# A change to a kernel

A Trainium2 kernel in Tile. Each change is traced through the code before it is run; then its result is given, and at the end why.

## The inputs

From the reference program:

~~~python
D_MODEL = 2048
BATCH = 1
SEQ = 256
DEPTH = 2
N_A_LAYERS = DEPTH // 2
N_B_LAYERS = DEPTH - N_A_LAYERS
RMS_EPS = 1e-6
ROPE_BASE = 10000.0
RET_HEADS = 8
RET_QK_DIM = D_MODEL // RET_HEADS
RET_V_DIM = 2 * D_MODEL // RET_HEADS
RET_CHUNK = 128
MLA_HEADS = D_MODEL // 128
MLA_NOPE_DIM = 128
MLA_ROPE_DIM = 64
MLA_V_DIM = 128
MLA_KV_RANK = 512
MLA_Q_RANK = 3 * MLA_KV_RANK
ATTN_BLOCK = 128
D_FF = 4 * D_MODEL
kernel_name = "yoco_retention_mla_hybrid"
_drawn_inputs = setup_inputs
def setup_inputs(seed: int = 0) -> dict:
    key = jax.random.key(seed)
    ks = jax.random.split(key, 24)
    f32 = jnp.float32
    out_gain = (2.0 * DEPTH) ** -0.5
    def w(k, shape, fan_in, gain=1.0):
        return jax.random.normal(k, shape, f32) * (gain * fan_in ** -0.5)
    def g(k, shape):
        return 1.0 + 0.02 * jax.random.normal(k, shape, f32)
    nA, nB = N_A_LAYERS, N_B_LAYERS
    ret_in_width = 2 * RET_HEADS * RET_QK_DIM + 2 * RET_HEADS * RET_V_DIM
    x = jax.random.normal(ks[0], (BATCH, SEQ, D_MODEL), f32)
    offset = jax.random.randint(ks[1], (BATCH, 1), 0, 1024, dtype=jnp.int32)
    positions = offset + jnp.arange(SEQ, dtype=jnp.int32)[None, :]
    return {
        "x": x,
        "positions": positions,
        "norm_mix": g(ks[2], (DEPTH, D_MODEL)),
        "norm_mlp": g(ks[3], (DEPTH, D_MODEL)),
        "ret_w_in": w(ks[4], (nA, D_MODEL, ret_in_width), D_MODEL),
        "ret_w_out": w(ks[5], (nA, RET_HEADS * RET_V_DIM, D_MODEL), RET_HEADS * RET_V_DIM, out_gain),
        "kv_norm_in": g(ks[6], (D_MODEL,)),
        "mla_w_kv_down": w(ks[7], (D_MODEL, MLA_KV_RANK + MLA_ROPE_DIM), D_MODEL),
        "mla_kv_norm": g(ks[8], (MLA_KV_RANK,)),
        "mla_w_kv_up": w(ks[9], (MLA_KV_RANK, MLA_HEADS * (MLA_NOPE_DIM + MLA_V_DIM)), MLA_KV_RANK),
        "mla_k_nope_norm": g(ks[10], (MLA_NOPE_DIM,)),
        "mla_k_pe_norm": g(ks[11], (MLA_ROPE_DIM,)),
        "mla_w_dq": w(ks[12], (nB, D_MODEL, MLA_Q_RANK), D_MODEL),
        "mla_q_norm": g(ks[13], (nB, MLA_Q_RANK)),
        "mla_w_uq": w(ks[14], (nB, MLA_Q_RANK, MLA_HEADS * (MLA_NOPE_DIM + MLA_ROPE_DIM)), MLA_Q_RANK),
        "mla_q_nope_norm": g(ks[15], (nB, MLA_NOPE_DIM)),
        "mla_q_pe_norm": g(ks[16], (nB, MLA_ROPE_DIM)),
        "mla_w_o": w(ks[17], (nB, MLA_HEADS * MLA_V_DIM, D_MODEL), MLA_HEADS * MLA_V_DIM, out_gain),
        "mlp_w1": w(ks[18], (DEPTH, D_MODEL, D_FF), D_MODEL),
        "mlp_w2": w(ks[19], (DEPTH, D_FF, D_MODEL), D_FF, out_gain),
    }
def setup_inputs(seed=0):
    import zlib
    import numpy as np
    out = dict(_drawn_inputs(seed))
    spreads = {}
    factors = {'norm_mix': 4.4,
     'norm_mlp': 3.551,
     'kv_norm_in': 8.0,
     'mla_kv_norm': 8.0,
     'mla_k_nope_norm': 8.0,
     'mla_k_pe_norm': 8.0,
     'mla_q_norm': 8.0,
     'mla_q_nope_norm': 8.0,
     'mla_q_pe_norm': 8.0}
    for name, (base, spread) in spreads.items():
        noise = np.random.default_rng([zlib.crc32(name.encode()), seed]).standard_normal(out[name].shape)
        drawn = base * np.exp(spread * noise) if base else spread * noise
        out[name] = jnp.asarray(drawn.astype(out[name].dtype))
    for name, factor in factors.items():
        out[name] = (out[name] * factor).astype(out[name].dtype)
    return out
~~~

## The kernel

This version passes the check below. Parts that the changes do not touch are left out, as marked.

~~~python
import itertools
import math
from contextlib import ExitStack
import numpy as np
import concourse.bass as bass
import concourse.tile as tile
from concourse import mybir
from concourse._compat import with_exitstack
F32 = mybir.dt.float32
F32R = mybir.dt.float32r
BF16 = mybir.dt.bfloat16
I32 = mybir.dt.int32
AF = mybir.ActivationFunctionType
ALU = mybir.AluOpType
AX = mybir.AxisListType
PSUM = bass.MemoryType.PSUM
P = 128
NT = 2
S = NT * P
D = 2048
KD = D // P
NB = 4
EPS = 1e-6
RH, RDK, RDV = 8, 256, 512
NOPE, ROPE, MV, KVR, QR = 128, 64, 128, 512, 1536
KV_NBS, Q_NB = (320, 256), 384
GROUPS = (4, 4, 4, 4)
SEVEN = (3, 5, 7)
PI = math.pi
G_MIX0, G_MLP0, G_KV, G_MIX1, G_MLP1 = 0, 16, 32, 48, 64
G_CKV, G_CQ, G_KN, G_QN, G_ALL = 80, 84, 96, 97, 98
C_INVR, C_INVM, C_MASK, C_ID, C_ALL = 0, 128, 160, 544, 672
MAGIC = 1.5 * 2.0**23
MAGIC_HI = 1.5 * 2.0**35
# ... lines 35 to 39 left out
@with_exitstack
def yoco(ctx: ExitStack, tc: tile.TileContext, a):
    nc = tc.nc
    pool = ctx.enter_context(tc.tile_pool(name="sb", bufs=1))
    psum = ctx.enter_context(tc.tile_pool(name="ps", bufs=1, space=PSUM))
    def f2k(shape, name, dtype=F32):
        return pool.tile([P, *shape], dtype, tag="f2k", bufs=14, name=name)
    def small(w, name):
        return pool.tile([P, w], F32, tag="small", bufs=36, name=name)
    def shaped(t, shape):
        v = t[:, : math.prod(shape)]
        return v.rearrange("p (a b) -> p a b", a=shape[0]) if len(shape) == 2 else v
    def bank(tag, shape, name):
        t = psum.tile([P, 512], F32, tag=tag, bufs=4 if tag == "acc" else 2, name=name)
        return shaped(t, shape)
    def two_banks(name):
        return psum.tile([P, 2, 512], F32, tag="at", bufs=1, name=name)
    def act_tile(name, dtype=F32R):
        return pool.tile([P, 2, 2, S], dtype, tag="act", bufs=24, name=name)
    queue = []
    clock, count = [0], itertools.count()
    def later(n, fn):
        queue.append((clock[0] + n, next(count), fn))
    def run_first():
        i = min(range(len(queue)), key=lambda i: queue[i][:2])
        due, _, fn = queue.pop(i)
        fn()
    def tick():
        clock[0] += 1
        while queue and min(q[0] for q in queue) <= clock[0]:
            run_first()
    def need(items, n):
        while len(items) < n:
            run_first()
    gains = pool.tile([P, G_ALL], F32, name="gains")
    cst = pool.tile([P, C_ALL], F32, name="cst")
    pos_i = pool.tile([P, NT], I32, name="pos_i")
    gpe = pool.tile([P, 2 * ROPE], F32, name="gpe")
    nc.scalar.dma_start(gains, a["gains"])
    ident = cst[:, C_ID : C_ID + P]
    mask = cst[:, C_MASK : C_MASK + 3 * P]
    neg_half = pool.tile([P, 16], F32, name="neg_half")
    nc.gpsimd.memset(neg_half, -0.5)
    warm = small(1, "warm")
    nc.scalar.copy(warm, neg_half[:, 0:1])
    nc.gpsimd.dma_start(pos_i, a["pos"])
    nc.gpsimd.dma_start(cst[:, :C_MASK], a["cst"][:, :C_MASK])
    dram = ctx.enter_context(tc.tile_pool(name="dr", bufs=1, space=bass.MemoryType.DRAM))
    x_home = [[dram.tile([P, 512], F32, name=f"xh_{t}_{b}") for b in range(NB)] for t in range(NT)]
    x = [[None] * NB for t in range(NT)]
    def x_tiles(home, name):
        for b in range(NB):
            both = act_tile(f"x_{name}{b}", F32)
            for t in range(NT):
                x[t][b] = both[:, t].rearrange("p i s -> p (i s)")
                nc.gpsimd.dma_start(x[t][b], home(t, b))
    def gain(col):
        return gains[:, col : col + 1]
    def rstd(total, n, w, name):
        m = small(w, f"{name}_m")
        nc.gpsimd.tensor_scalar(m, total, 1.0 / n, EPS, op0=ALU.mult, op1=ALU.add)
        r = small(w, f"{name}_r")
        nc.gpsimd.tensor_tensor(r, m, neg_half[:, :w], op=ALU.pow)
        return r
    def rstds(total, sizes, name):
        w = total.free_size()
        m, r = small(w, f"{name}_m"), small(w, f"{name}_r")
        view = m.rearrange("p (t i h) -> p t i h", t=NT, i=len(sizes))
        for i, n in enumerate(sizes):
            nc.vector.tensor_scalar(view[:, :, i], total[:, :, i], 1.0 / n, EPS, op0=ALU.mult, op1=ALU.add)
        nc.gpsimd.tensor_tensor(r, m, neg_half[:, :w], op=ALU.pow)
        return r.rearrange("p (t i h) -> p t i h", t=NT, i=len(sizes))
    def square_sum(src, acc, name):
        junk = pool.tile([P, 512], BF16, tag="junk", bufs=2, name=f"{name}_sq")
        nc.scalar.activation(junk[:, : src.free_size()], src, AF.Square, accum_out=acc)
    def split(h, l, src, scale=None):
        if scale is None:
            nc.scalar.copy(h, src)
            nc.vector.tensor_tensor(l, src, h.bitcast(F32), op=ALU.subtract)
        else:
            nc.scalar.activation(h, src, AF.Copy, scale=scale)
            nc.vector.scalar_tensor_tensor(
                l, src, scale, h.bitcast(F32), op0=ALU.mult, op1=ALU.subtract
            )
    def split_act(v, src, scales=(None, None)):
        if scales == (None, None):
            split(v[:, :, 0], v[:, :, 1], src)
        else:
            for j in range(2):
                split(v[:, j, 0], v[:, j, 1], src[:, j], scales[j])
    def transposed(srcs, name):
        tp = bank("tp", [2, S], name)
        for j in range(2):
            for t in range(NT):
                nc.tensor.transpose(tp[:, j, t * P : (t + 1) * P], srcs(t, j), ident)
        return tp
    def stream(w, chunk, cols, name, use, done=None, before=None):
        raw = pool.tile([P, 2048], F32, tag="raw", bufs=3, name=f"{name}_raw")
# ... lines 138 to 140 left out
        for half in range(2):
            wh = pool.tile([P, 1024], F32R, tag="wh", bufs=5, name=f"{name}_wh{half}")
            wl = pool.tile([P, 1024], F32R, tag="wl", bufs=5, name=f"{name}_wl{half}")
# ... lines 144 to 159 left out
        tick()
    def piece(w, chunk, acc, act, g, nk, nb, name, before=None, done=None):
        if before is None:
            need(act, 2 * g + 2)
        def use(half, wh, wl):
            for j in range(2):
                k = g * 4 + half * 2 + j
# ... lines 167 to 175 left out
        )
    def gemm_t(w, chunk0, act, nk, name, done):
        acc = accs(512, name)
        n = nk // 8
        for g in range(n):
            need(act, 4 * g + 4)
            def use(half, wh, wl):
                for j in range(4):
                    k = g * 8 + half * 4 + j
                    a = act[k // 2][:, k % 2]
                    for f in range(2):
                        cols = slice(j * 256 + f * P, j * 256 + (f + 1) * P)
                        def low():
                            nc.tensor.matmul(acc[f][:, 0:S], wl[:, cols], a[:, 0], start=False, stop=False)
                        if k > 0:
                            low()
                        nc.tensor.matmul(
                            acc[f], wh[:, cols], a.rearrange("p i s -> p (i s)"), start=k == 0, stop=k == nk - 1
                        )
                        if k == 0:
                            low()
            stream(w, chunk0 + g, 2048, f"{name}{g}", use, (lambda: done(acc)) if g == n - 1 else None)
    def quad(w, chunk, x, mm, name):
        raw = pool.tile([P, 2048], F32, tag="raw", bufs=3, name=f"{name}_raw")
        nc.sync.dma_start(raw, w[chunk])
        v, more = x
        def a(t, k):
            return [v[:, k, i, t * P : (t + 1) * P] for i in range(2)]
        def s(n):
            return [more[:, n // 2, i, n % 2 * P : (n % 2 + 1) * P] for i in range(2)]
        def parts(src, n, part):
            wh = pool.tile([P, 1024], F32R, tag="wh", bufs=5, name=f"{name}_wh{part}")
            wl = pool.tile([P, 1024], F32R, tag="wl", bufs=5, name=f"{name}_wl{part}")
            split(wh[:, : n * 512], wl[:, : n * 512], src)
            return [[i[:, j * 512 : (j + 1) * 512] for i in (wh, wl)] for j in range(n)]
        if more is None:
            b11, b22 = parts(raw[:, 0:1024], 2, 0)
            mm("c11", a(0, 0), b11)
            mm("c21", a(1, 0), b11)
            mm("c12", a(0, 1), b22)
            mm("c22", a(1, 1), b22)
            b12, b21 = parts(raw[:, 1024:], 2, 1)
            mm("c12", a(0, 0), b12)
            mm("c22", a(1, 0), b12)
            mm("c11", a(0, 1), b21)
            mm("c21", a(1, 1), b21)
            return
        b11, b22 = parts(raw[:, 0:1024], 2, 0)
        u = [pool.tile([P, 2, 512], F32, tag="us", bufs=2, name=f"{name}_u{i}") for i in range(2)]
        nc.vector.tensor_tensor(
            u[0], raw[:, 0:1024].rearrange("p (i n) -> p i n", i=2),
            raw[:, 1024:1536].unsqueeze(1).to_broadcast([P, 2, 512]), op=ALU.add,
        )
        nc.vector.tensor_tensor(u[1][:, 0], u[0][:, 0], raw[:, 512:1024], op=ALU.add)
        nc.vector.tensor_tensor(u[1][:, 1], u[1][:, 0], raw[:, 1536:], op=ALU.add)
        mm("p1", a(0, 0), b11)
        mm("c12", s(3), b22)
        (b21,) = parts(raw[:, 1536:], 1, 1)
        mm("c11", a(0, 1), b21)
        u2, u4 = parts(u[1].rearrange("p i n -> p (i n)"), 2, 2)
        mm("c21", a(1, 1), u4)
        mm("p6", s(2), u2)
        u1, u3 = parts(u[0].rearrange("p i n -> p (i n)"), 2, 3)
        mm("p5", s(1), u1)
        mm("p7", s(0), u3)
    def gemm_pair(w, chunk0, act, kinds, name, done):
        made = {}
        total, count = {}, {}
        for seven in kinds:
            for key in ("c11", "c12", "c21"):
                total[key] = total.get(key, 0) + (1 if seven else 2)
            for key in ("p1", "p5", "p6", "p7") if seven else ("c22", "c22"):
                total[key] = total.get(key, 0) + 1
        def get(key):
            if key not in made:
                if key in ("p6", "p7"):
                    both = two_banks(f"{name}_p67")
                    made["p6"], made["p7"] = both[:, 0], both[:, 1]
                else:
                    made[key] = bank("tp" if key[0] == "p" else "acc", [512], f"{name}_{key}")
            return made[key]
        def mm(key, lhs, rhs):
            dst, n = get(key), count.get(key, 0)
            count[key] = n + 1
            (ah, al), (bh, bl) = lhs, rhs
            nc.tensor.matmul(dst, ah, bh, start=n == 0, stop=False)
            nc.tensor.matmul(dst, ah, bl, start=False, stop=False)
            nc.tensor.matmul(dst, al, bh, start=False, stop=n == total[key] - 1)
        for i in range(len(kinds)):
            need(act, i + 1)
            quad(w, chunk0 + i, act[i], mm, f"{name}{i}")
            if i == len(kinds) - 1:
                queue.append((clock[0] + 1, -1, lambda: pair_out(made, name, done)))
            tick()
    def pair_out(c, name, done):
        o = {}
        for key in ("c22", "c12", "c11", "c21", "p1", "p5"):
            o[key] = f2k([512], f"{name}_{key}")
            nc.scalar.copy(o[key], c[key])
        v, u = (f2k([512], f"{name}_{i}") for i in "vu")
        nc.vector.tensor_tensor(v, c["p6"], o["p1"], op=ALU.add)
        nc.vector.tensor_tensor(u, c["p7"], v, op=ALU.add)
        def rest():
            nc.vector.tensor_tensor(v, o["p5"], v, op=ALU.subtract)
            nc.vector.tensor_tensor(o["p5"], o["p5"], u, op=ALU.subtract)
            done([[(o["c11"], o["p1"]), (o["c12"], v)], [(o["c21"], u), (o["c22"], o["p5"])]])
        later(1, rest)
    def summed(c):
        for row in c:
            for block in row:
                nc.vector.tensor_tensor(block[0], block[0], block[1], op=ALU.add)
        return [[block[0] for block in row] for row in c]
    def with_sums(blocks, name):
        blocks = blocks.rearrange("p j (t n) -> p (j t) n", t=NT)
        sums = f2k([4, P], f"{name}_sum")
        nc.vector.tensor_tensor(sums[:, 0:2], blocks[:, 0:2], blocks[:, 1:4:2], op=ALU.subtract)
        nc.vector.tensor_tensor(sums[:, 2], sums[:, 1], blocks[:, 0], op=ALU.subtract)
        nc.vector.tensor_tensor(sums[:, 3], blocks[:, 2], sums[:, 2], op=ALU.add)
        more = act_tile(f"{name}_more")
        split_act(more, sums.rearrange("p (j t) n -> p j (t n)", j=2))
        return more
    def accs(nb, name):
        return [bank("acc", [nb], f"{name}_acc{t}") for t in range(NT)]
    def gemm(w, chunk0, act, nk, nb, name, done, before=None):
        acc = accs(nb, name)
        n = nk // 4
        for g in range(n - 1):
            piece(w, chunk0 + g, acc, act, g, nk, nb, name, before)
        last_piece(w, chunk0, acc, act, nk, nb, name, done, before)
    def last_piece(w, chunk0, acc, act, nk, nb, name, done, before=None):
        g = nk // 4 - 1
        piece(w, chunk0 + g, acc, act, g, nk, nb, name, before, done)
    def gemm_blocks(w, chunk_of, act, nk, name, done):
        n = nk // 4
        first = [accs(512, f"{name}{b}") for b in range(2)]
        for b in range(2):
            for g in range(n - 1):
                piece(w, chunk_of(b) + g, first[b], act, g, nk, 512, f"{name}{b}")
        for b in range(2):
            last_piece(w, chunk_of(b), first[b], act, nk, 512, f"{name}{b}", lambda acc, b=b: done(b, acc))
        for b in range(2, NB):
            gemm(w, chunk_of(b), act, nk, 512, f"{name}{b}", lambda acc, b=b: done(b, acc))
    def x_block_t(blocks, b, g0s, outs, name, sums):
        for k2 in range(2):
# ... lines 320 to 322 left out
            for g0, out in zip(g0s, outs):
# ... lines 324 to 334 left out
                else:
                    split_act(v, tp, scales)
                    out.append((v, None))
    def x_rstd(ss, name):
        r = []
        for t in range(NT):
# ... lines 341 to 343 left out
        return r
    def add_to_x(acc, b, ss, name):
        for t in range(NT):
            for part in acc[t] if isinstance(acc[t], tuple) else (acc[t],):
                nc.vector.tensor_tensor(x[t][b], part, x[t][b], op=ALU.add)
            if ss is not None:
                square_sum(x[t][b], ss[t][:, b : b + 1], f"{name}_{t}{b}")
    def into_next(ss, g0s, outs, r, name, sums=False):
        def done(b, acc):
            add_to_x(acc, b, ss, name)
            blocks = [x[t][b] for t in range(NT)]
            for t in range(NT):
                nc.gpsimd.dma_start(x_home[t][b], blocks[t])
            later(1, lambda: x_block_t(blocks, b, g0s, outs, name, sums))
            if b == NB - 1:
                r.extend(x_rstd(ss, name))
        return done
    c1, c2, c3 = _pi_parts()
    pos_f = pool.tile([P, NT], F32, name="pos_f")
    def sincos(inv, w, name):
        n = NT * w
        ang = f2k([NT, w], f"{name}_ang")
        for t in range(NT):
            nc.gpsimd.tensor_scalar(ang[:, t], inv, pos_f[:, t : t + 1], None, op0=ALU.mult)
        flat = ang.rearrange("p t w -> p (t w)")
        k = f2k([2, n], f"{name}_k")
        for i in range(2):
            nc.gpsimd.tensor_scalar(k[:, i], flat, 1 / (2 * PI), 0.25 * i, op0=ALU.mult, op1=ALU.add)
        nc.gpsimd.tensor_scalar(k, k, MAGIC, -MAGIC, op0=ALU.add, op1=ALU.add)
        kh = f2k([2, n], f"{name}_kh")
        nc.gpsimd.tensor_scalar(kh, k, MAGIC_HI, -MAGIC_HI, op0=ALU.add, op1=ALU.add)
        kl = f2k([2, n], f"{name}_kl")
        nc.gpsimd.tensor_tensor(kl, k, kh, op=ALU.subtract)
        r = f2k([2, n], f"{name}_rr")
        both = flat.unsqueeze(1).to_broadcast([P, 2, n])
        part = f2k([2, n], f"{name}_part")
        def less(dst, src, kk, c):
            nc.gpsimd.tensor_scalar(part, kk, c, None, op0=ALU.mult)
            nc.gpsimd.tensor_tensor(dst, src, part, op=ALU.subtract)
        less(r, both, kh, c1)
        for kk, c in ((kl, c1), (kh, c2), (kl, c2), (k, c3)):
            less(r, r, kk, c)
        nc.gpsimd.tensor_scalar(r[:, 1], r[:, 1], PI / 2, None, op0=ALU.add)
        nc.gpsimd.tensor_scalar(k, r, 1 / (2 * PI), MAGIC, op0=ALU.mult, op1=ALU.add)
        nc.gpsimd.tensor_scalar(k, k, -MAGIC, None, op0=ALU.add)
        for c in (c1, c2 + c3):
            less(r, r, k, c)
        lim = 3.1415925
        nc.gpsimd.tensor_scalar(r, r, lim, -lim, op0=ALU.min, op1=ALU.max)
        def finish():
            sc = f2k([2, NT, w], f"{name}_sc")
            nc.scalar.activation(sc.rearrange("p i t w -> p i (t w)"), r, AF.Sin)
            return sc
        return finish
    scale = (NOPE + ROPE) ** -0.5
    rope_tab = pool.tile([P, 2, S], F32, tag="us", bufs=2, name="rope_tab")
    pe_tabs = [[pool.tile([P, 2, ROPE], F32, name=f"petab{t}{i}") for i in range(2)] for t in range(NT)]
    gqn = pool.tile([P, 1], F32, name="gqn")
    def mla_tables():
        sm = mla_sc[0]()
        for t in range(NT):
            for i, s in ((0, 1.0), (1, scale)):
                tab = pe_tabs[t][i]
                g = gpe[:, i * ROPE : (i + 1) * ROPE]
                for half in range(2):
                    cols = slice(half * 32, half * 32 + 32)
                    other = slice(32 - half * 32, 64 - half * 32)
                    nc.vector.scalar_tensor_tensor(
                        tab[:, 0, cols], sm[:, 1, t], s, g[:, cols], op0=ALU.mult, op1=ALU.mult
                    )
                    nc.vector.scalar_tensor_tensor(
                        tab[:, 1, cols], sm[:, 0, t], s * (2 * half - 1), g[:, other], op0=ALU.mult, op1=ALU.mult
                    )
    def ret_tables():
        nc.vector.tensor_copy(pos_f, pos_i)
        ret_sc.append(sincos(cst[:, C_INVR : C_INVR + 128], 128, "tr"))
    def scale_tables():
        r0.extend(x_rstd(ss0, "n0"))
        sc = ret_sc[0]()
        scaled = f2k([2, NT, P], "tr_scaled")
        for t in range(NT):
            nc.vector.tensor_scalar(scaled[:, :, t], sc[:, :, t], r0[t], None, op0=ALU.mult)
        def turn():
            nc.scalar.copy(rope_tab, transposed(lambda t, j: scaled[:, j, t], "tr_tp"))
        later(1, turn)
    act0, r0, y_act, ret_sc, mla_sc = [], [], [], [], []
    def first_inputs(c):
        t = f2k([2, S], f"x0t_{c}")
        nc.sync.dma_start(t, a["xt"][:, 2 * c : 2 * c + 2, :])
        v = act_tile(f"a0_{c}")
        split_act(v, t, [gain(G_MIX0 + 2 * c + j) for j in range(2)])
        act0.append(v)
    ss0 = [small(NB, f"ss0_{t}") for t in range(NT)]
    def x_in(t, b):
        return a["x"][t * P : (t + 1) * P, b * 512 : (b + 1) * 512]
    def load_x(b):
        for t in range(NT):
            x0 = f2k([512], f"x0_{t}{b}")
            nc.sync.dma_start(x0, x_in(t, b))
            square_sum(x0, ss0[t][:, b : b + 1], f"n0_{t}{b}")
    def start(half):
        first_inputs(half)
        if half == 0:
            ret_tables()
        if half == 7:
            nc.sync.dma_start(cst[:, C_MASK:], a["cst"][:, C_MASK:])
            nc.sync.dma_start(gpe, a["gpe"])
            for b in range(NB):
                later(2 + b, lambda b=b: load_x(b))
            later(5, scale_tables)
            later(12, lambda: mla_sc.append(sincos(cst[:, C_INVM : C_INVM + 32], 32, "tm")))
            later(20, mla_tables)
    def ret_rope(acc, out, name, wait):
        u = f2k([2, S], f"{name}_u")
        for i in range(2):
            nc.scalar.copy(u[:, i], acc[i][:, S:])
            nc.vector.tensor_tensor(u[:, i], acc[i][:, 0:S], u[:, i], op=ALU.add)
        def rotate():
            q = f2k([2, S], f"{name}_q")
            v = f2k([2, S], f"{name}_v")
            cos = rope_tab[:, 1].unsqueeze(1).to_broadcast([P, 2, S])
            nc.vector.tensor_tensor(q, u, cos, op=ALU.mult)
            for i in range(2):
                nc.vector.tensor_tensor(v[:, i], u[:, 1 - i], rope_tab[:, 0], op=ALU.mult)
            nc.vector.tensor_tensor(q[:, 0], q[:, 0], v[:, 0], op=ALU.subtract)
            nc.vector.tensor_tensor(q[:, 1], q[:, 1], v[:, 1], op=ALU.add)
            out.append(q)
        later(wait, rotate)
    def ret_scores(h, qk, out):
        dec = f2k([S], f"dec{h}")
        nc.sync.dma_start(dec, a["decay"][h])
        def go():
            q, k = qk
            sc = bank("tp", [3 * P], f"sc{h}")
            for m in range(NT):
                dst = sc[:, m * S : m * S + S - m * P]
                for j in range(2):
                    nc.tensor.matmul(dst, k[:, j, m * P : (m + 1) * P], q[:, j, m * P : S], start=j == 0, stop=j == 1)
            st = f2k([3 * P], f"st{h}")
            nc.vector.tensor_tensor(st[:, 0:S], sc[:, 0:S], dec, op=ALU.mult)
            nc.vector.tensor_tensor(st[:, S:], sc[:, S:], dec[:, 0:P], op=ALU.mult)
            sh = f2k([3 * P], f"sh{h}", F32R)
            sl = f2k([3 * P], f"sl{h}", F32R)
            split(sh, sl, st)
            out.extend((sh, sl))
        return go
    def ret_out(h, s, v, gate):
        o = two_banks(f"o{h}")
        ys = []
        for t in range(NT):
            for m in range(t + 1):
                lo = m * S + (t - m) * P
                sh, sl = (i[:, lo : lo + P] for i in s)
                vh, vl = v[m]
                nc.tensor.matmul(o[:, t], sh, vh, start=m == 0, stop=False)
                nc.tensor.matmul(o[:, t], sh, vl, start=False, stop=False)
                nc.tensor.matmul(o[:, t], sl, vh, start=False, stop=m == t)
        for t in range(NT):
            so = small(1, f"so{h}{t}")
            square_sum(o[:, t], so, f"o{h}{t}")
            ro = rstd(so, RDV, 1, f"o{h}{t}")
            y = f2k([512], f"y{h}{t}")
            nc.vector.scalar_tensor_tensor(y, o[:, t], ro, gate[t], op0=ALU.mult, op1=ALU.mult)
            ys.append(y)
        def turn():
            for k2 in range(2):
                tp = transposed(lambda t, j: ys[t][:, (2 * k2 + j) * P : (2 * k2 + j + 1) * P], f"ytp{h}{k2}")
                yt = act_tile(f"y{h}{k2}")
                split_act(yt, tp)
                y_act.append(yt)
        later(2, turn)
    for h in range(RH):
        qk, gate, v, s = [], [], [], []
        wait = 7 if h == 0 else 0
        def gated(acc, h=h, gate=gate, wait=wait):
            src = acc
            if wait:
                src = [f2k([512], f"gate_raw{t}") for t in range(NT)]
                for t in range(NT):
                    nc.scalar.copy(src[t], acc[t])
            def silu():
                for t in range(NT):
                    g = f2k([512], f"gate{h}{t}")
                    nc.scalar.activation(g, src[t], AF.Silu, scale=r0[t])
                    gate.append(g)
            later(wait, silu)
        def valued(acc, h=h, v=v, s=s, gate=gate):
            for t in range(NT):
                vh = f2k([512], f"vh{h}{t}", F32R)
                vl = f2k([512], f"vl{h}{t}", F32R)
                split(vh, vl, acc[t], r0[t])
                v.append((vh, vl))
            later(1, lambda: ret_out(h, s, v, gate))
        def keyed(acc, h=h, qk=qk, s=s, wait=wait):
            ret_rope(acc, qk, f"rk{h}", max(wait - 4, 0))
            later(max(wait - 4, 0) + 1, ret_scores(h, qk, s))
        gemm(a["ret_w_gv"], h * 4, act0, KD, 512, f"rg{h}", gated, None if h else start)
        gemm_t(
            a["ret_w_qk"], h * 2, act0, KD, f"rq{h}",
            lambda acc, h=h, qk=qk, wait=wait: ret_rope(acc, qk, f"rq{h}", max(wait - 2, 0)),
        )
        gemm_t(a["ret_w_qk"], (RH + h) * 2, act0, KD, f"rk{h}", keyed)
        gemm(a["ret_w_gv"], (RH + h) * 4, act0, KD, 512, f"rv{h}", valued)
    ss = [small(NB, f"ss1_{t}") for t in range(NT)]
    act, r = [], []
    x_tiles(x_in, "ro")
    gemm_blocks(
        a["ret_w_out"], lambda b: b * 8, y_act, 32, "ro", into_next(ss, [G_MLP0], [act], r, "n1", True)
    )
    def mlp(layer, act, r, done):
        w1, w2 = a[f"mlp_w1_{layer}"], a[f"mlp_w2_{layer}"]
        f0 = 0
        for gi, nf in enumerate(GROUPS):
            hid, blocks = [], []
            kinds = [i in SEVEN for i in range(2 * nf)]
            last = gi == len(GROUPS) - 1
            def up(c, p, hid=hid, blocks=blocks):
                need(r, NT)
                c = summed(c)
                for t in range(NT):
                    for i in range(2):
                        nc.scalar.activation(c[t][i], c[t][i], AF.Relu, scale=r[t])
                def turn(i):
                    for q in (2 * i, 2 * i + 1):
                        name = f"hid{layer}_{p}{q}"
                        tp = transposed(
                            lambda t, j: c[t][q // 2][:, (q % 2 * 2 + j) * P : (q % 2 * 2 + j + 1) * P], f"{name}_tp"
                        )
                        u = f2k([2, S], f"{name}_u")
                        nc.scalar.activation(u, tp, AF.Square)
                        v = act_tile(name)
                        split_act(v, u)
                        blocks.append((v, with_sums(u, name) if len(blocks) in SEVEN else None))
                        hid.append(v)
                later(0, lambda: turn(0))
                later(1, lambda: turn(1))
            for p in range(f0 // 2, (f0 + nf) // 2):
                gemm_pair(
                    w1, p * 8, act, [i in SEVEN for i in range(8)], f"u{layer}_{p}", lambda c, p=p, up=up: up(c, p)
                )
            if last:
                x_tiles(lambda t, b: x_home[t][b], f"mlp{layer}")
            for p in range(2):
                if last and p:
                    for b in (2, 3):
                        need(hid, 2 * nf)
                        gemm(
                            a[f"mlp_w2t_{layer}"], (b - 2) * nf, hid, 4 * nf, 512, f"d{layer}_{gi}{b}",
                            lambda acc, b=b: done(b, acc),
                        )
                    continue
                def add(c, p=p, last=last):
                    for j in range(2):
                        b = 2 * p + j
                        if last:
                            later(2 * j, lambda b=b, j=j: done(b, [c[t][j] for t in range(NT)]))
                            continue
                        for t in range(NT):
                            for part in c[t][j]:
                                nc.gpsimd.dma_start(x_home[t][b], part, accum_op=ALU.add)
                gemm_pair(w2, p * 32 + 2 * f0, blocks, kinds, f"d{layer}_{gi}{p}", add)
            f0 += nf
    ss = [small(NB, f"ss2_{t}") for t in range(NT)]
    act_kv, act_q, r2 = [], [], []
    mlp(0, act, r, into_next(ss, [G_KV, G_MIX1], [act_kv, act_q], r2, "n2"))
    need(r2, 2)
    def pe_rope(dst, u, src, t, i, heads):
        def tab(j, lo, n):
            return pe_tabs[t][i][:, j, lo : lo + n].unsqueeze(1).to_broadcast([P, heads, n])
        nc.vector.tensor_tensor(dst, src, tab(0, 0, 64), op=ALU.mult)
        nc.vector.tensor_tensor(u[:, :, 0:32], src[:, :, 32:64], tab(1, 0, 32), op=ALU.mult)
        nc.vector.tensor_tensor(u[:, :, 32:64], src[:, :, 0:32], tab(1, 32, 32), op=ALU.mult)
        nc.vector.tensor_tensor(dst, dst, u, op=ALU.add)
# ... lines 617 to 619 left out
    kpe_t = pool.tile([P, 2, S], F32R, name="kpe_t")
    def downed(acc, b):
# ... lines 622 to 629 left out
        for t in range(NT):
# ... lines 631 to 645 left out
            kps.append(parts.bitcast(F32))
        def turn():
            tp = transposed(lambda t, j: kps[t][:, j].rearrange("p h c -> p (h c)"), "kpe_tp")
            nc.scalar.copy(kpe_t, tp)
            for k2 in range(2):
                tp = transposed(lambda t, j: down[t][k2][:, j * P : (j + 1) * P], f"ckvtp{k2}")
                v = act_tile(f"ckv{k2}")
                split_act(v, tp, [gain(G_CKV + 2 * k2 + j) for j in range(2)])
                ckv.append(v)
# ... lines 655 to 658 left out
    cq, rq = [], []
    def queried(acc, b):
        cqb = []
        for t in range(NT):
# ... lines 663 to 666 left out
            if b == 2:
                tot = small(1, f"cqtot{t}")
                nc.vector.reduce_sum(tot, ssq[t], axis=AX.X)
                rq.append(rstd(tot, QR, 1, f"cq{t}"))
        def turn():
            for k2 in range(2):
                tp = transposed(lambda t, j: cqb[t][:, (2 * k2 + j) * P : (2 * k2 + j + 1) * P], f"cqtp{b}{k2}")
                v = act_tile(f"cq{b}{k2}")
                split_act(v, tp, [gain(G_CQ + b * 4 + 2 * k2 + j) for j in range(2)])
                cq.append(v)
# ... lines 677 to 679 left out
    k_t, v_s, vs = [], [], []
    def keyed(acc, b):
        if b % 2 == 0:
            vs.append(act_tile(f"v{b}", F32))
        vt = vs[-1][:, b % 2].rearrange("p t (h c) -> p t h c", h=2)
        v_s.append(vt)
        kr = []
        s2 = small(2 * NT, f"skn{b}").rearrange("p (t i h) -> p t i h", t=NT, i=1)
        for t in range(NT):
            src = acc[t].rearrange("p (h c) -> p h c", h=2)
            k = f2k([2, 2, NOPE], f"kn{b}{t}")
            nc.scalar.activation(k[:, 0], src[:, :, 0:NOPE], AF.Copy, scale=rc[t])
            nc.scalar.activation(vt[:, t], src[:, :, NOPE:], AF.Copy, scale=rc[t])
            nc.vector.tensor_tensor(k[:, 1], k[:, 0], k[:, 0], op=ALU.mult)
            nc.vector.reduce_sum(s2[:, t, 0], k[:, 1], axis=AX.X)
            kr.append(k)
        rn = rstds(s2, [NOPE], f"kn{b}")
        for t in range(NT):
            k = kr[t]
            nc.vector.tensor_tensor(
                k[:, 1], k[:, 0], rn[:, t, 0].unsqueeze(2).to_broadcast([P, 2, NOPE]), op=ALU.mult
            )
        def turn():
            tp = transposed(lambda t, j: kr[t][:, 1, j], f"kntp{b}")
            kt = act_tile(f"kt{b}")
            split(kt[:, 0], kt[:, 1], tp, gain(G_KN))
            k_t.append(kt)
        later(2, turn)
    for b in range(8):
        gemm(a["mla_w_kv_up"], b, ckv, 4, 512, f"ku{b}", lambda acc, b=b: keyed(acc, b))
    nc.vector.tensor_scalar(gqn, gain(G_QN), scale, None, op0=ALU.mult)
    o_act = []
    def query(acc, b):
# ... lines 713 to 723 left out
        for t in range(NT):
# ... lines 725 to 738 left out
            qr.append((q, parts.bitcast(F32)))
        def turn():
            tp = transposed(lambda t, j: qr[t][0][:, j, 0:NOPE], f"qntp{b}")
            raw = f2k([2, S], f"qt{b}")
            nc.scalar.activation(raw, tp, AF.Copy, scale=gqn)
            qt = [f2k([2, S], f"qt{b}{i}", F32R) for i in range(2)]
            split(qt[0], qt[1], raw)
            tp = transposed(lambda t, j: qr[t][1][:, j].rearrange("p i c -> p (i c)"), f"qptp{b}")
            qpe = f2k([2, S], f"qpe{b}", F32R)
            nc.scalar.copy(qpe, tp)
            later(3, lambda: score(b, qt, qpe))
        later(3, turn)
    def score(b, qt, qpe):
        sc = two_banks(f"s{b}")
# ... lines 753 to 780 left out
        for t in range(NT):
            for hh in range(2):
                i = 2 * t + hh
                view = p[t][:, hh]
                nc.vector.tensor_scalar(view, view, inv[:, i : i + 1], None, op0=ALU.mult)
        def turn():
            pt = []
            for hh in range(2):
                tp = bank("tp", [3 * P], f"ptp{b}{hh}")
                for i, src in enumerate((p[0][:, hh], p[1][:, hh, 0:P], p[1][:, hh, P:])):
                    nc.tensor.transpose(tp[:, i * P : (i + 1) * P], src, ident)
                o = f2k([3 * P], f"pt{b}{hh}")
                nc.scalar.copy(o, tp)
                pt.append(o)
            later(2, lambda: values(b, pt))
        later(3, turn)
    def values(b, pt):
        o = bank("tp", [2, S], f"ao{b}")
        for hh in range(2):
            nc.tensor.matmul(o[:, hh], v_s[b][:, 0, hh], pt[hh][:, 0:S], start=True, stop=False)
            nc.tensor.matmul(o[:, hh, P:S], v_s[b][:, 1, hh], pt[hh][:, S:], start=False, stop=True)
        v = act_tile(f"ot{b}")
        split_act(v, o)
        o_act.append(v)
    for b in range(8):
        gemm(a["mla_w_uq"], b * 3, cq, 12, Q_NB, f"uq{b}", lambda acc, b=b: query(acc, b))
    ss = [small(NB, f"ss3_{t}") for t in range(NT)]
    act, r = [], []
    x_tiles(lambda t, b: x_home[t][b], "wo")
    gemm_blocks(a["mla_w_o"], lambda b: b * 4, o_act, KD, "wo", into_next(ss, [G_MLP1], [act], r, "n3", True))
    def finish(b, acc):
        add_to_x(acc, b, None, "")
        for t in range(NT):
            nc.sync.dma_start(a["out"][t * P : (t + 1) * P, b * 512 : (b + 1) * 512], x[t][b])
    mlp(1, act, r, finish)
    while queue:
        run_first()
def _chunks(w, nb, kb=4):
    k, n = w.shape
    w = w.reshape(k // (kb * P), kb, P, n // nb, nb).transpose(3, 0, 2, 1, 4)
    return np.ascontiguousarray(w).reshape(-1, P, kb * nb)
def _quads(w):
    k, n = w.shape
    w = w.reshape(k // 256, 2, P, n // 1024, 2, 512).transpose(3, 0, 2, 1, 4, 5)
    w = np.stack([w[:, :, :, 0, 0], w[:, :, :, 1, 1], w[:, :, :, 0, 1], w[:, :, :, 1, 0]], axis=3)
    return np.ascontiguousarray(w).reshape(-1, P, 2048)
# ... lines 827 to 833 left out
    cst = np.zeros((P, C_ALL), f)
# ... lines 835 to 843 left out
def kernel(**inputs):
# ... lines 845 to 848 left out
    def cols(v):
        return v.reshape(-1, P).T
    mix, mlp = g["norm_mix"], g["norm_mlp"]
    gains = np.concatenate(
        [cols(v) for v in (
            mix[0], mlp[0], g["kv_norm_in"], mix[1], mlp[1], g["mla_kv_norm"], g["mla_q_norm"][0],
            g["mla_k_nope_norm"], g["mla_q_nope_norm"][0],
        )], axis=1)
    gpe = np.concatenate([g["mla_k_pe_norm"], g["mla_q_pe_norm"][0]])
    cst, dec = _constants()
    w_in = g["ret_w_in"][0]
    arrays = {
        "x": x,
        "xt": x.T.reshape(KD, P, S).transpose(1, 0, 2),
        "pos": g["positions"].reshape(NT, P).T,
        "gains": gains,
        "gpe": np.broadcast_to(gpe, (P, 2 * ROPE)),
        "cst": cst,
        "decay": dec,
        "ret_w_qk": _chunks(w_in[:, : 2 * RH * RDK], RDK, 8),
        "ret_w_gv": _chunks(np.concatenate([w_in[:, -RH * RDV :], w_in[:, 2 * RH * RDK : -RH * RDV]], axis=1), RDV),
        "ret_w_out": _chunks(g["ret_w_out"][0], 512),
        "mla_w_kv_up": _chunks(g["mla_w_kv_up"], 512),
        "mla_w_dq": _chunks(g["mla_w_dq"][0], 512),
        "mla_w_uq": _chunks(g["mla_w_uq"][0], Q_NB),
        "mla_w_o": _chunks(g["mla_w_o"][0], 512),
    }
    down = g["mla_w_kv_down"]
    arrays["mla_w_kv_down_0"] = _chunks(np.concatenate([down[:, :256], down[:, 512:]], axis=1), KV_NBS[0])
    arrays["mla_w_kv_down_1"] = _chunks(down[:, 256:512], KV_NBS[1])
    for i in range(2):
        arrays[f"mlp_w1_{i}"] = _quads(g["mlp_w1"][i])
        arrays[f"mlp_w2_{i}"] = _quads(g["mlp_w2"][i])
        arrays[f"mlp_w2t_{i}"] = _chunks(g["mlp_w2"][i][-512 * GROUPS[-1] :, 1024:], 512)
    arrays = {n: np.ascontiguousarray(v) for n, v in arrays.items()}
    nc = bacc.Bacc("TRN2", target_bir_lowering=False, num_devices=1)
    aps = {
        n: nc.dram_tensor(f"in_{n}", v.shape, mybir.dt.from_np(v.dtype), kind="ExternalInput").ap()
        for n, v in arrays.items()
    }
    aps["out"] = nc.dram_tensor("out_0", (S, D), F32, kind="ExternalOutput").ap()
# ... lines 890 to 894 left out
~~~

## The check

Each version is built for the chip and then run in the instruction-level simulator with its race detector on. The run must end, and the outputs must be finite and agree with the reference within bounds. A version can fail by a data race, a semaphore race, a deadlock, NaN or inf, wrong values, a read of memory that it has not written, or a refusal by the build. The simulator fills memory that was never written with NaN and refuses most reads of bytes that still belong to an earlier tile. Tile gives a tile its slot at its first write; tiles of one tag take their slots in the order in which the code first writes them, while other ready work may be reordered; a deadlock over slots is found when the kernel is built.

## Change 1, to the kernel above

~~~diff
--- before.py
+++ after.py
@@ -82,17 +82,25 @@
     nc.gpsimd.memset(neg_half, -0.5)
     warm = small(1, "warm")
     nc.scalar.copy(warm, neg_half[:, 0:1])
-    nc.gpsimd.dma_start(pos_i, a["pos"])
-    nc.gpsimd.dma_start(cst[:, :C_MASK], a["cst"][:, :C_MASK])
     dram = ctx.enter_context(tc.tile_pool(name="dr", bufs=1, space=bass.MemoryType.DRAM))
     x_home = [[dram.tile([P, 512], F32, name=f"xh_{t}_{b}") for b in range(NB)] for t in range(NT)]
     x = [[None] * NB for t in range(NT)]
-    def x_tiles(home, name):
-        for b in range(NB):
+    def x_tiles(name):
+        def bring(b):
             both = act_tile(f"x_{name}{b}", F32)
             for t in range(NT):
                 x[t][b] = both[:, t].rearrange("p i s -> p (i s)")
-                nc.gpsimd.dma_start(x[t][b], home(t, b))
+                nc.gpsimd.dma_start(x[t][b], x_home[t][b])
+        for b in range(NB):
+            later(2 * b, lambda b=b: bring(b))
+    def to_home(c, p):
+        for j in range(2):
+            for t in range(NT):
+                for part in c[t][j]:
+                    nc.gpsimd.dma_start(x_home[t][2 * p + j], part, accum_op=ALU.add)
+    def into_x(done, c, p):
+        for j in range(2):
+            later(2 * j, lambda j=j: done(2 * p + j, [c[t][j] for t in range(NT)]))
     def gain(col):
         return gains[:, col : col + 1]
     def rstd(total, n, w, name):
@@ -110,7 +118,7 @@
         nc.gpsimd.tensor_tensor(r, m, neg_half[:, :w], op=ALU.pow)
         return r.rearrange("p (t i h) -> p t i h", t=NT, i=len(sizes))
     def square_sum(src, acc, name):
-        junk = pool.tile([P, 512], BF16, tag="junk", bufs=2, name=f"{name}_sq")
+        junk = pool.tile([P, 512], BF16, tag="junk", bufs=1, name=f"{name}_sq")
         nc.scalar.activation(junk[:, : src.free_size()], src, AF.Square, accum_out=acc)
     def split(h, l, src, scale=None):
         if scale is None:
@@ -263,7 +271,8 @@
             nc.tensor.matmul(dst, al, bh, start=False, stop=n == total[key] - 1)
         for i in range(len(kinds)):
             need(act, i + 1)
-            quad(w, chunk0 + i, act[i], mm, f"{name}{i}")
+            v, more = act[i]
+            quad(w, chunk0 + i, (v, more if kinds[i] else None), mm, f"{name}{i}")
             if i == len(kinds) - 1:
                 queue.append((clock[0] + 1, -1, lambda: pair_out(made, name, done)))
             tick()
@@ -362,6 +371,8 @@
     pos_f = pool.tile([P, NT], F32, name="pos_f")
     def sincos(inv, w, name):
         n = NT * w
+        def f2k(shape, name):
+            return shaped(act_tile(name, F32).rearrange("p j i s -> p (j i s)"), shape)
         ang = f2k([NT, w], f"{name}_ang")
         for t in range(NT):
             nc.gpsimd.tensor_scalar(ang[:, t], inv, pos_f[:, t : t + 1], None, op0=ALU.mult)
@@ -391,12 +402,12 @@
         lim = 3.1415925
         nc.gpsimd.tensor_scalar(r, r, lim, -lim, op0=ALU.min, op1=ALU.max)
         def finish():
-            sc = f2k([2, NT, w], f"{name}_sc")
-            nc.scalar.activation(sc.rearrange("p i t w -> p i (t w)"), r, AF.Sin)
-            return sc
+            sc = f2k([2, n], f"{name}_sc")
+            nc.scalar.activation(sc, r, AF.Sin)
+            return sc.rearrange("p i (t w) -> p i t w", t=NT)
         return finish
     scale = (NOPE + ROPE) ** -0.5
-    rope_tab = pool.tile([P, 2, S], F32, tag="us", bufs=2, name="rope_tab")
+    rope_tab = pool.tile([P, 2, S], F32, name="rope_tab")
     pe_tabs = [[pool.tile([P, 2, ROPE], F32, name=f"petab{t}{i}") for i in range(2)] for t in range(NT)]
     gqn = pool.tile([P, 1], F32, name="gqn")
     def mla_tables():
@@ -425,14 +436,21 @@
             nc.vector.tensor_scalar(scaled[:, :, t], sc[:, :, t], r0[t], None, op0=ALU.mult)
         def turn():
             nc.scalar.copy(rope_tab, transposed(lambda t, j: scaled[:, j, t], "tr_tp"))
-        later(1, turn)
-    act0, r0, y_act, ret_sc, mla_sc = [], [], [], [], []
+        later(2, turn)
+    act0, sums0, r0, ret_sc, mla_sc = [], [], [], [], []
     def first_inputs(c):
         t = f2k([2, S], f"x0t_{c}")
         nc.sync.dma_start(t, a["xt"][:, 2 * c : 2 * c + 2, :])
         v = act_tile(f"a0_{c}")
         split_act(v, t, [gain(G_MIX0 + 2 * c + j) for j in range(2)])
         act0.append(v)
+        sums0.append(None)
+        if c in SEVEN:
+            def sum_up():
+                for j in range(2):
+                    nc.scalar.activation(t[:, j], t[:, j], AF.Copy, scale=gain(G_MIX0 + 2 * c + j))
+                sums0[c] = with_sums(t, f"a0s_{c}")
+            later(9 + c, sum_up)
     ss0 = [small(NB, f"ss0_{t}") for t in range(NT)]
     def x_in(t, b):
         return a["x"][t * P : (t + 1) * P, b * 512 : (b + 1) * 512]
@@ -443,16 +461,21 @@
             square_sum(x0, ss0[t][:, b : b + 1], f"n0_{t}{b}")
     def start(half):
         first_inputs(half)
-        if half == 0:
+        if half == 3:
+            nc.sync.dma_start(pos_i, a["pos"])
+            nc.sync.dma_start(cst, a["cst"])
+            nc.sync.dma_start(gpe, a["gpe"])
+        if half == 5:
             ret_tables()
         if half == 7:
-            nc.sync.dma_start(cst[:, C_MASK:], a["cst"][:, C_MASK:])
-            nc.sync.dma_start(gpe, a["gpe"])
             for b in range(NB):
                 later(2 + b, lambda b=b: load_x(b))
             later(5, scale_tables)
             later(12, lambda: mla_sc.append(sincos(cst[:, C_INVM : C_INVM + 32], 32, "tm")))
             later(20, mla_tables)
+            for b in range(NB):
+                for t in range(NT):
+                    later(20 + b, lambda t=t, b=b: nc.gpsimd.dma_start(x_home[t][b], x_in(t, b)))
     def ret_rope(acc, out, name, wait):
         u = f2k([2, S], f"{name}_u")
         for i in range(2):
@@ -487,7 +510,7 @@
             split(sh, sl, st)
             out.extend((sh, sl))
         return go
-    def ret_out(h, s, v, gate):
+    def ret_out(h, s, v, gate, y_act):
         o = two_banks(f"o{h}")
         ys = []
         for t in range(NT):
@@ -509,47 +532,77 @@
             for k2 in range(2):
                 tp = transposed(lambda t, j: ys[t][:, (2 * k2 + j) * P : (2 * k2 + j + 1) * P], f"ytp{h}{k2}")
                 yt = act_tile(f"y{h}{k2}")
-                split_act(yt, tp)
-                y_act.append(yt)
+                more = None
+                if len(y_act) in (SEVEN if h < RH // 2 else SEVEN[1:]):
+                    u = f2k([2, S], f"yu{h}{k2}")
+                    nc.scalar.copy(u, tp)
+                    split_act(yt, u)
+                    more = with_sums(u, f"y{h}{k2}")
+                else:
+                    split_act(yt, tp)
+                y_act.append((yt, more))
         later(2, turn)
+    ss = [small(NB, f"ss1_{t}") for t in range(NT)]
+    act, r = [], []
+    into_n1 = into_next(ss, [G_MLP0], [act], r, "n1", True)
+    halves = [[], []]
+    def ret_projected(h, qk, gate, v, s):
+        wait = 0 if h else 7
+        def keyed(acc):
+            ret_rope(acc, qk, f"rk{h}", max(wait - 4, 0))
+            later(max(wait - 4, 0) + 1, ret_scores(h, qk, s))
+        gemm_t(a["ret_w_qk"], h * 2, act0, KD, f"rq{h}", lambda acc: ret_rope(acc, qk, f"rq{h}", max(wait - 2, 0)))
+        gemm_t(a["ret_w_qk"], (RH + h) * 2, act0, KD, f"rk{h}", keyed)
+    def ret_valued(src, h, s, v, gate):
+        for t in range(NT):
+            vh = f2k([512], f"vh{h}{t}", F32R)
+            vl = f2k([512], f"vl{h}{t}", F32R)
+            split(vh, vl, src[t], r0[t])
+            v.append((vh, vl))
+        later(1, lambda: ret_out(h, s, v, gate, halves[h // 4]))
+    def ret_out_half(i):
+        w = a["ret_w_out"]
+        if i:
+            x_tiles("ro")
+        for p in range(2):
+            first = SEVEN[1:] if i else SEVEN
+            def done(c, p=p):
+                into_x(into_n1, c, p) if i else to_home(c, p)
+            gemm_pair(w, p * 16 + 8 * i, halves[i], [k in first for k in range(8)], f"ro{i}{p}", done)
     for h in range(RH):
         qk, gate, v, s = [], [], [], []
-        wait = 7 if h == 0 else 0
-        def gated(acc, h=h, gate=gate, wait=wait):
-            src = acc
-            if wait:
+        if h == 0:
+            def gated(acc, gate=gate):
                 src = [f2k([512], f"gate_raw{t}") for t in range(NT)]
                 for t in range(NT):
                     nc.scalar.copy(src[t], acc[t])
-            def silu():
-                for t in range(NT):
-                    g = f2k([512], f"gate{h}{t}")
-                    nc.scalar.activation(g, src[t], AF.Silu, scale=r0[t])
-                    gate.append(g)
-            later(wait, silu)
-        def valued(acc, h=h, v=v, s=s, gate=gate):
+                def silu():
+                    for t in range(NT):
+                        g = f2k([512], f"gate0{t}")
+                        nc.scalar.activation(g, src[t], AF.Silu, scale=r0[t])
+                        gate.append(g)
+                later(7, silu)
+            gemm(a["ret_w_gv0"], 0, act0, KD, 512, "rg0", gated, start)
+            ret_projected(h, qk, gate, v, s)
+            gemm(
+                a["ret_w_gv0"], 4, act0, KD, 512, "rv0",
+                lambda acc, v=v, s=s, gate=gate: ret_valued(acc, 0, s, v, gate),
+            )
+            continue
+        def paired(c, h=h, gate=gate, v=v, s=s):
+            c = summed(c)
             for t in range(NT):
-                vh = f2k([512], f"vh{h}{t}", F32R)
-                vl = f2k([512], f"vl{h}{t}", F32R)
-                split(vh, vl, acc[t], r0[t])
-                v.append((vh, vl))
-            later(1, lambda: ret_out(h, s, v, gate))
-        def keyed(acc, h=h, qk=qk, s=s, wait=wait):
-            ret_rope(acc, qk, f"rk{h}", max(wait - 4, 0))
-            later(max(wait - 4, 0) + 1, ret_scores(h, qk, s))
-        gemm(a["ret_w_gv"], h * 4, act0, KD, 512, f"rg{h}", gated, None if h else start)
-        gemm_t(
-            a["ret_w_qk"], h * 2, act0, KD, f"rq{h}",
-            lambda acc, h=h, qk=qk, wait=wait: ret_rope(acc, qk, f"rq{h}", max(wait - 2, 0)),
-        )
-        gemm_t(a["ret_w_qk"], (RH + h) * 2, act0, KD, f"rk{h}", keyed)
-        gemm(a["ret_w_gv"], (RH + h) * 4, act0, KD, 512, f"rv{h}", valued)
-    ss = [small(NB, f"ss1_{t}") for t in range(NT)]
-    act, r = [], []
-    x_tiles(x_in, "ro")
-    gemm_blocks(
-        a["ret_w_out"], lambda b: b * 8, y_act, 32, "ro", into_next(ss, [G_MLP0], [act], r, "n1", True)
-    )
+                nc.scalar.activation(c[t][0], c[t][0], AF.Silu, scale=r0[t])
+                gate.append(c[t][0])
+            ret_valued([c[t][1] for t in range(NT)], h, s, v, gate)
+        ret_projected(h, qk, gate, v, s)
+        if h == RH // 2:
+            ret_out_half(0)
+        need(r0, NT)
+        while None in [sums0[k] for k in SEVEN]:
+            run_first()
+        gemm_pair(a["ret_w_gv"], (h - 1) * 8, list(zip(act0, sums0)), [k in SEVEN for k in range(8)], f"rp{h}", paired)
+    ret_out_half(1)
     def mlp(layer, act, r, done):
         w1, w2 = a[f"mlp_w1_{layer}"], a[f"mlp_w2_{layer}"]
         f0 = 0
@@ -578,11 +631,12 @@
                 later(0, lambda: turn(0))
                 later(1, lambda: turn(1))
             for p in range(f0 // 2, (f0 + nf) // 2):
+                seven = SEVEN if p or layer else SEVEN[1:]
                 gemm_pair(
-                    w1, p * 8, act, [i in SEVEN for i in range(8)], f"u{layer}_{p}", lambda c, p=p, up=up: up(c, p)
+                    w1, p * 8, act, [i in seven for i in range(8)], f"u{layer}_{p}", lambda c, p=p, up=up: up(c, p)
                 )
             if last:
-                x_tiles(lambda t, b: x_home[t][b], f"mlp{layer}")
+                x_tiles(f"mlp{layer}")
             for p in range(2):
                 if last and p:
                     for b in (2, 3):
@@ -593,14 +647,7 @@
                         )
                     continue
                 def add(c, p=p, last=last):
-                    for j in range(2):
-                        b = 2 * p + j
-                        if last:
-                            later(2 * j, lambda b=b, j=j: done(b, [c[t][j] for t in range(NT)]))
-                            continue
-                        for t in range(NT):
-                            for part in c[t][j]:
-                                nc.gpsimd.dma_start(x_home[t][b], part, accum_op=ALU.add)
+                    into_x(done, c, p) if last else to_home(c, p)
                 gemm_pair(w2, p * 32 + 2 * f0, blocks, kinds, f"d{layer}_{gi}{p}", add)
             f0 += nf
     ss = [small(NB, f"ss2_{t}") for t in range(NT)]
@@ -806,7 +853,7 @@
         gemm(a["mla_w_uq"], b * 3, cq, 12, Q_NB, f"uq{b}", lambda acc, b=b: query(acc, b))
     ss = [small(NB, f"ss3_{t}") for t in range(NT)]
     act, r = [], []
-    x_tiles(lambda t, b: x_home[t][b], "wo")
+    x_tiles("wo")
     gemm_blocks(a["mla_w_o"], lambda b: b * 4, o_act, KD, "wo", into_next(ss, [G_MLP1], [act], r, "n3", True))
     def finish(b, acc):
         add_to_x(acc, b, None, "")
@@ -857,6 +904,9 @@
     gpe = np.concatenate([g["mla_k_pe_norm"], g["mla_q_pe_norm"][0]])
     cst, dec = _constants()
     w_in = g["ret_w_in"][0]
+    gv = np.stack(
+        [w_in[:, -RH * RDV :].reshape(D, RH, RDV), w_in[:, 2 * RH * RDK : -RH * RDV].reshape(D, RH, RDV)], axis=2
+    )
     arrays = {
         "x": x,
         "xt": x.T.reshape(KD, P, S).transpose(1, 0, 2),
@@ -866,8 +916,9 @@
         "cst": cst,
         "decay": dec,
         "ret_w_qk": _chunks(w_in[:, : 2 * RH * RDK], RDK, 8),
-        "ret_w_gv": _chunks(np.concatenate([w_in[:, -RH * RDV :], w_in[:, 2 * RH * RDK : -RH * RDV]], axis=1), RDV),
-        "ret_w_out": _chunks(g["ret_w_out"][0], 512),
+        "ret_w_gv0": _chunks(gv[:, 0].reshape(D, 2 * RDV), RDV),
+        "ret_w_gv": _quads(gv[:, 1:].reshape(D, (RH - 1) * 2 * RDV)),
+        "ret_w_out": _quads(g["ret_w_out"][0]),
         "mla_w_kv_up": _chunks(g["mla_w_kv_up"], 512),
         "mla_w_dq": _chunks(g["mla_w_dq"][0], 512),
         "mla_w_uq": _chunks(g["mla_w_uq"][0], Q_NB),
~~~

### Trace

1. Hunks in order.
 - The `pos_i` and `cst` loads leave gpsimd. `x_tiles` defers each `bring(b)` by 2b ticks and always reads `x_home`. `to_home` and `into_x` are factored out.
 - `junk` goes from 2 buffers to 1.
 - `gemm_pair` passes `more` only where `kinds[i]` is set.
 - `sincos` temporaries move from tag `f2k` to `act`; `rope_tab` leaves tag `us`; its `turn` goes from `later(1)` to `later(2)`.
 - `first_inputs` keeps t for c=3,5,7 and forms `sums0`. `start` moves the loads to half 3 and copies x into `x_home`.
 - `ret_out` builds `more` tiles. Heads 1 to 7 use `gemm_pair`, and `ret_w_out` runs as two halves.
 - MLP layer 0, p=0 uses `SEVEN[1:]`. Host layouts of gv and `ret_w_out` change.

2. Weight layout. The gv stack is [D, 8, 2, 512] with gate first. `gv[:, 0]` gives chunks 0..3 gate and 4..7 value, matching `gemm(..., 0` and `gemm(..., 4`. `gv[:, 1:]` is 7 column blocks of 1024 with 8 quads each, so `(h - 1) * 8` is right: h=1 reads 0..7, h=4 reads 24..31, h=7 reads 48..55. Column half 0 is gate, and `paired` applies Silu to `c[t][0]`. `ret_w_out` has K=4096, so 16 quads per p; `p*16 + 8*i` covers 0..31. These indices agree.

3. Accumulation counts. `total` comes from `kinds`. Previously `quad` chose by `more`; now `more if kinds[i] else None` makes both agree, even where layer 0's `act[3]` may own a sum that `SEVEN[1:]` ignores. Where kinds is True, does `more` exist? halves[0] builds it at 3,5,7, halves[1] at 5,7, and `sums0` at 3,5,7 behind `while None in [...]`. In each case the start and stop flags land on the first and last write.

4. Reads moved in time. `pos_i` and `cst` load at half 3; `ret_tables` runs at half 5, `mla_tables` much later. `ident` is first used by the table turn. Writers precede readers.

5. Clock. `stream` ticks once. rg0 takes clocks 0..4, and half 7 falls at clock 3 if `before` runs inside its piece (unseen lines). `load_x` is due 5..8 and `scale_tables` 8, after `load_x(3)` by count. The rope turn is due 10. Could a rotation precede it and read an unwritten `rope_tab`? rq0 ends at clock 6; queued as `pair_out` is, its rotation is due 6+5=11, and rk0's 8+3=11. A direct call before the tick would give 10 with a lower count, ahead of the turn. The deciding lines of `stream` are left out, so this remains a residual risk.

6. PSUM. In a seven pair, `p1`,`p5` take both tp banks and p6/p7 take `at` from the first seven quad until `pair_out`. A turn emitted in that window would wait, and if it writes f2k before `pair_out` does, slots could lock.
 - h=1: rq1 and rk1 end at clock 16. Scores (due 17) and sum_up (13, 16, 19) are forced before the pair. i=3 starts at clock 19. `mla_tables` at 23 uses no PSUM.
 - The pair ends at 24, rest 25, `ret_out` 26, turn 28, scores(2) 29; the next pair's i=3 starts at 31. Clear.
 - h=4: pair 3 ends at 48, turn 52, scores 53; ro0 starts at 52 and opens p1 at 55. Clear.
 - h=7: the pair ends at 112 and ro1 starts at once. `ret_out` is due 114 and turn 116; i=3 would open p1 at 115, but `SEVEN[1:]` opens at i=5, clock 117. Clear, and the y index 7 sum comes from that turn.
 - ro1 p=0 ends at 120: `done` at 121 and 123, `x_block_t` at 122 and 124; p=1 opens at 125. p=1 ends at 128: blocks at 130 and 132; MLP p=0 opens at 133 with `SEVEN[1:]`. It fits by one tick, with `x_block_t` partly unseen.

7. `act` slots, 24. Early: 8 inputs, 6 `sincos` tiles and one sc; later 11 + 7 + 2 = 20. Before ro0: 11 inputs with sums plus 11 y tiles = 22. After ro0 the first y set is free: 11 + 10 = 21. x tiles come after the last reader of act0: 10 + 4, plus the first next-stage blocks, 5, is 19. No cycle.

8. `f2k` slots, 14. x0t3, x0t5 and x0t7 are held to 13, 16 and 19. Near clock 11: 3 held, 2 raw gates, 2 gates, q, u/q/v and dec = 11, about 12 at worst. At 13: 3 + vh/vl 4 + gates 2 + sh/sl 2 + one sum = 12; x0t3 frees and two y make 13. A pair's 8 output tiles plus sh/sl is 10; after `summed`, 4 + 4 + 2. Fits.

9. `x_home`. The copies are due 23..26; the first `to_home` is at 61, and `bring` at 113 and later follows both halves-0 additions (61, 69). In the MLP's last group `bring` is due within 6 ticks and `done` comes after 8. For `wo`, `bring(0)` precedes the first `done`, which follows 7 pieces. The skill warns under DMA that an accumulating DMA beside another access of the same bytes loses data; these are DRAM tiles whose writes Tile orders by semaphore.

10. Operands. `sum_up` scales t in place with a [P,1] gain after `split_act` reads it, so the sums match the scaled blocks. `ret_valued` now reads SBUF for heads 1 to 7, legal on ScalarE and VectorE. The `sincos` views flatten 1024 floats and take at most 512. One junk buffer only serialises ScalarE.

11. Space, bytes per partition: f2k 28672, act 98304, raw 24576, wh+wl 40960, us 8192, junk 1024, small 1152 (32 B each), gains 416, cst 2688, gpe 512, neg_half 64, three 32 B tiles 96, rope_tab 2048, petabs 2048, kpe_t 2048. Sum 212800. Usable is about 208 KiB (the Trainium skill's SBUF page). Only a few bytes remain, unless hidden lines hold another persistent tile. Net growth is 2048 − 1024.

12. Weighing. No certain fault appears. The narrow points are the few bytes left and the unseen `done` timing in `stream`. The riskiest new access is h=7's turn on the tp banks during ro1, closed by `first = SEVEN[1:] if i else SEVEN`. The forecast is a pass; behind it stand a build refusal over space or slots, then a read of unwritten `rope_tab`.

Verdict before the run: it passes the check (chance of passing: 79 in 100).

### Result

The version passed the check. It also gave the right result on a Trainium2 chip.

## Why change 1 passed

A near version deadlocked:

~~~text
DeadlockException: Deadlock detected!
Tile rp13_u1_1180 (needed by I-1182, InstTensorTensor from kernel.py::237) is waiting for a slot of tag 'us' of pool 'sb' (bufs=2); all of that tag's slots are held by rope_tab_81, rp13_u0_1179.
Tile rp16_raw_1298 (needed by I-1299, InstDMACopy from kernel.py::208) is waiting for a slot of tag 'raw' of pool 'sb' (bufs=3); all of that tag's slots are held by rp13_raw_1173, rp14_raw_1220, rp15_raw_1254.
If the tiles on a line above must be live at the same time, raise bufs= for their tag or give some of them another tag.
  line 937, in kernel: with tile.TileContext(nc) as tc:
~~~

From that version to this one (the hunks that bear on the fault; 4 others are left out):

~~~diff
--- before.py
+++ after.py
@@ -44,5 +44,5 @@
     psum = ctx.enter_context(tc.tile_pool(name="ps", bufs=1, space=PSUM))
     def f2k(shape, name, dtype=F32):
-        return pool.tile([P, *shape], dtype, tag="f2k", bufs=15, name=name)
+        return pool.tile([P, *shape], dtype, tag="f2k", bufs=14, name=name)
     def small(w, name):
         return pool.tile([P, w], F32, tag="small", bufs=36, name=name)
@@ -372,4 +372,6 @@
     def sincos(inv, w, name):
         n = NT * w
+        def f2k(shape, name):
+            return shaped(act_tile(name, F32).rearrange("p j i s -> p (j i s)"), shape)
         ang = f2k([NT, w], f"{name}_ang")
         for t in range(NT):
@@ -401,10 +403,10 @@
         nc.gpsimd.tensor_scalar(r, r, lim, -lim, op0=ALU.min, op1=ALU.max)
         def finish():
-            sc = f2k([2, NT, w], f"{name}_sc")
-            nc.scalar.activation(sc.rearrange("p i t w -> p i (t w)"), r, AF.Sin)
-            return sc
+            sc = f2k([2, n], f"{name}_sc")
+            nc.scalar.activation(sc, r, AF.Sin)
+            return sc.rearrange("p i (t w) -> p i t w", t=NT)
         return finish
     scale = (NOPE + ROPE) ** -0.5
-    rope_tab = pool.tile([P, 2, S], F32, tag="us", bufs=2, name="rope_tab")
+    rope_tab = pool.tile([P, 2, S], F32, name="rope_tab")
     pe_tabs = [[pool.tile([P, 2, ROPE], F32, name=f"petab{t}{i}") for i in range(2)] for t in range(NT)]
     gqn = pool.tile([P, 1], F32, name="gqn")
~~~

The weakest place is tag `us`. It has two slots, and a seven quad first-writes both `u[0]` and `u[1]`. `u[1]` is computed from `u[0]`, and both are read by later splits, so the two are live together.

`rope_tab` is written once and read by `rotate` for every head up to h=7. In the near version it still had `tag="us", bufs=2`. The first seven quad of head 1, i=3, is named `rp13`. `rp13_u0_1179` took the other slot, and `rp13_u1_1180` waited on `rope_tab_81`, whose readers for heads 2 to 7 come after this pair in the code. The message names exactly these holders. Its `raw` line follows: `rp13_raw_1173`, `rp14_raw_1220` and `rp15_raw_1254` could not be released, so `rp16` got no slot.

Here `rope_tab = pool.tile([P, 2, S], F32, name="rope_tab")` has a slot of its own and both `us` slots are free for the quads. It costs 2048 bytes; the cut of `f2k` from 15 to 14 frees 2048, and moving the `sincos` temporaries to `act` relieves `f2k`.

The kernel before the change shared the tag safely, because `quad` with sums first ran in the MLP, after the last rotation. The deciding rule, that a live tile keeps its slot, is shown by the message.

The trace in hindsight. One sum is wrong: the terms that step 8 lists near clock 11 (3 held, 2 raw gates, 2 gates, q, u/q/v and dec) add up to 12, not 11, which is still within the 14 slots. No step decided the case either: step 1 records that `rope_tab` leaves tag `us`, and step 11 charges 8192 bytes for two `us` slots and 2048 for `rope_tab`, but nowhere are the live `us` tiles counted against bufs=2 for head 1's pair. Steps 6 to 8 check the tp banks, `act` and `f2k` only. The recount agrees: 212800 bytes, only just within about 208 KiB, and the openings at clocks 117, 125 and 133. Step 8's "about 12 at worst" is an estimate. Steps 5, 6 and 11 lean on left-out lines of `stream`, `x_block_t` and possible hidden tiles. The pass settles the doubt about an unwritten `rope_tab`, the space and the slot cycles.

To carry over. When a change makes a routine with several simultaneously live tiles of a small tag run earlier, count those tiles together with every long-lived tile of that tag whose last reader now comes later, and compare with bufs.
